# A change to a kernel

A Trainium2 kernel in raw Bass. Each change is traced through the code before it is run; then its result is given, and at the end why.

## The inputs

From the reference program:

~~~python
D_MODEL = 1024
BATCH = 1
SEQ = 512
DEPTH = 2
DEC_BATCH = 8
DEC_SEQ = 1
PAST_LEN = 4096
PAGE_SIZE = 128
A_HEADS = 8
A_NOPE = 64
A_ROPE = 32
A_V = 64
A_Q_LORA = 384
A_KV_LORA = 256
ROPE_BASE = 10000.0
ATT_BLOCK = 128
SM_SCALE = (A_NOPE + A_ROPE) ** -0.5
B_HEADS = 4
B_DK = 128
B_DV = 128
B_CHUNK = 16
C_WIDTH = D_MODEL
C_KERNEL = 3
D_FF = ((8 * D_MODEL // 3 + 127) // 128) * 128
RMS_EPS = 1e-6
N_AB_LAYERS = (DEPTH + 1) // 2
N_C_LAYERS = DEPTH // 2
AB_SPLITS = (A_Q_LORA, A_KV_LORA, A_ROPE, B_HEADS * B_DK, B_HEADS * B_DK, B_HEADS * B_DV, B_HEADS * B_DV)
AB_IN = A_Q_LORA + A_KV_LORA + A_ROPE + 2 * B_HEADS * B_DK + 2 * B_HEADS * B_DV
AB_MIX = A_HEADS * A_V + B_HEADS * B_DV
kernel_name = 'hybrid_mla_hgrn2_shortconv_macaron_step'
_drawn_inputs = setup_inputs
def setup_inputs(seed: int = 0) -> dict:
    key = jax.random.key(seed)
    ks = jax.random.split(key, 24)
    f32 = jnp.float32
    n_pages = PAST_LEN // PAGE_SIZE
    n_pool = (DEC_BATCH * n_pages * 5) // 4
    def w(k, shape, fan_in):
        return jax.random.normal(k, shape, f32) * (fan_in ** -0.5)
    def gain(k, shape):
        return 1.0 + 0.05 * jax.random.normal(k, shape, f32)
    page_table = jax.random.permutation(ks[6], n_pool)[:DEC_BATCH * n_pages].reshape(DEC_BATCH, n_pages).astype(jnp.int32)
    return {
        'x_prompt': jax.random.normal(ks[0], (BATCH, SEQ, D_MODEL), f32),
        'x_sample': jax.random.normal(ks[1], (DEC_BATCH, DEC_SEQ, D_MODEL), f32),
        'cache_ckv': jax.random.normal(ks[2], (N_AB_LAYERS, n_pool, PAGE_SIZE, A_KV_LORA), f32),
        'cache_kpe': jax.random.normal(ks[3], (N_AB_LAYERS, n_pool, PAGE_SIZE, A_ROPE), f32),
        'state_hgrn': 0.5 * jax.random.normal(ks[4], (N_AB_LAYERS, DEC_BATCH, B_HEADS, B_DK, B_DV), f32),
        'state_conv': jax.random.normal(ks[5], (N_C_LAYERS, DEC_BATCH, C_KERNEL - 1, C_WIDTH), f32),
        'page_table': page_table,
        'norm_g': gain(ks[7], (DEPTH, 3, D_MODEL)),
        'final_norm_g': gain(ks[8], (D_MODEL,)),
        'w_ffn_gate': w(ks[9], (DEPTH, 2, D_MODEL, D_FF), D_MODEL),
        'w_ffn_up': w(ks[10], (DEPTH, 2, D_MODEL, D_FF), D_MODEL),
        'w_ffn_down': w(ks[11], (DEPTH, 2, D_FF, D_MODEL), D_FF),
        'w_in_ab': w(ks[12], (N_AB_LAYERS, D_MODEL, AB_IN), D_MODEL),
        'g_q_lora': gain(ks[13], (N_AB_LAYERS, A_Q_LORA)),
        'g_kv_lora': gain(ks[14], (N_AB_LAYERS, A_KV_LORA)),
        'w_uq': w(ks[15], (N_AB_LAYERS, A_Q_LORA, A_HEADS * (A_NOPE + A_ROPE)), A_Q_LORA),
        'w_ukv': w(ks[16], (N_AB_LAYERS, A_KV_LORA, A_HEADS * (A_NOPE + A_V)), A_KV_LORA),
        'hgrn_lower_bound': 0.1 * jax.random.normal(ks[17], (DEPTH + 1, B_HEADS * B_DK), f32),
        'g_hgrn_out': gain(ks[18], (N_AB_LAYERS, B_DV)),
        'w_out_ab': w(ks[19], (N_AB_LAYERS, AB_MIX, D_MODEL), AB_MIX),
        'w_in_c': w(ks[20], (N_C_LAYERS, D_MODEL, 3 * C_WIDTH), D_MODEL),
        'w_conv_c': w(ks[21], (N_C_LAYERS, C_KERNEL, C_WIDTH), C_KERNEL),
        'w_out_c': w(ks[22], (N_C_LAYERS, C_WIDTH, D_MODEL), C_WIDTH),
    }
def setup_inputs(seed=0):
    import zlib
    import numpy as np
    out = dict(_drawn_inputs(seed))
    spreads = {}
    factors = {'cache_ckv': 2.826, 'cache_kpe': 5.191, 'g_q_lora': 8.0}
    for name, (base, spread) in spreads.items():
        noise = np.random.default_rng([zlib.crc32(name.encode()), seed]).standard_normal(out[name].shape)
        drawn = base * np.exp(spread * noise) if base else spread * noise
        out[name] = jnp.asarray(drawn.astype(out[name].dtype))
    for name, factor in factors.items():
        out[name] = (out[name] * factor).astype(out[name].dtype)
    return out
~~~

## The kernel

This version passes the check below. Parts that the changes do not touch are left out, as marked.

~~~python
from contextlib import ExitStack
import numpy as np
import concourse.bass as bass
from concourse import mybir
from concourse.alu_op_type import AluOpType as ALU
F32 = mybir.dt.float32
F32R = mybir.dt.float32r
I32 = mybir.dt.int32
ACT = mybir.ActivationFunctionType
AX = mybir.AxisListType
P = 128
D_MODEL, SEQ, BATCH_D, D_FF = 1024, 512, 8, 2816
NT = SEQ + BATCH_D
HALF = NT // 2
KC = D_MODEL // P
FC = D_FF // P
HEADS, NOPE, ROPE, VDIM, Q_LORA, KV_LORA = 8, 64, 32, 64, 384, 256
QC, CC = Q_LORA // P, KV_LORA // P
BH, DK = 4, 128
CHUNK = 16
PAGE, PAGES, POOL = 128, 32, 320
SM_SCALE = (NOPE + ROPE) ** -0.5
EPS = 1e-6
NEG = -1e30
UNIT = 8 * P
# ... lines 26 to 30 left out
C_CQ, C_CKV, C_KPE, C_F, C_Q, C_I, C_G = 0, 3, 5, 6, 10, 14, 18
UQ_UNITS, UKV_UNITS = 3, 2
# ... lines 33 to 37 left out
U0, G0 = {}, {}
_u = _g = 0
for _name, _units, _groups in PHASES:
    U0[_name], G0[_name] = _u, _g
    _u, _g = _u + _units, _g + _groups
N_UNITS = _u
BLOCKS = SEQ // P
CH_BLK = P // CHUNK
ROWG = 2
RG = P // ROWG
CH_ROW = CH_BLK // ROWG
HG = BH * BLOCKS
JOB = 2
SK = 3
SR = (KV_LORA + ROPE) // SK
S_W = SK * P
RING = 8
COLG = 4
CG = P // COLG
# ... lines 57 to 67 left out
C_IDENT, C_ONES, C_ROPE, C_CAUSAL, C_INTRA, C_CHUNK, C_EPS, C_SEL, C_EVEN, C_ODD, C_DIAG, C_W = 0, 128, 256, 776, 904, 1032, 1036, 1037, 1165, 1166, 1167, 1175
G_NORM, G_FINAL, G_Q, G_KV, G_LB, G_OUT, G_CONV, G_W = 0, 48, 56, 59, 61, 73, 74, 98
def build(nc, dram):
    ctx = ExitStack()
    with ctx:
        sems = {}
        def S(name):
            if name not in sems:
                sems[name] = ctx.enter_context(nc.semaphore(name))
            return sems[name]
# ... lines 78 to 86 left out
        raw = [tile(f"raw{i}", [P, 8, P]) for i in range(3)]
# ... lines 88 to 91 left out
        at_r = top[0]
        r = tile("r", [P, NT])
        cst = tile("cst", [P, C_W])
        gain = tile("gain", [P, G_W])
# ... lines 96 to 98 left out
        k_pe = tile("k_pe", [P, NT])
# ... lines 100 to 108 left out
        def tiles_at(start, *specs):
            out = []
            for name, shape, *dt in specs:
                out.append(tile(name, shape, dt[0] if dt else F32, offset=start))
                start += (int(np.prod(shape[1:])) * 4 + 31) // 32 * 32
            assert start <= nc.sbuf_usable_end, (name, start, nc.sbuf_usable_end)
            return out
# ... lines 116 to 121 left out
        z_i, kd = tiles_at(R(16), ("z_i", [P, BH, NT]), ("kd", [P, BH, SEQ]))
        z_g, ke = tiles_at(R(24), ("z_g", [P, BH, NT]), ("ke", [P, BH, SEQ]))
        st4, st5, st6, st7 = tiles_at(R(28), *[(f"st{i}", [P, BH, P]) for i in range(4, BATCH_D)])
        m_hi, m_lo = tiles_at(R(16), ("m_hi", [P, KC, NT], F32R), ("m_lo", [P, KC, NT], F32R))
        z_q, = tiles_at(R(32), ("z_q", [P, BH, NT]))
# ... lines 127 to 131 left out
        ckv = z_mla[:, QC:QC + CC, :]
# ... lines 133 to 140 left out
        work = R(36)
        kdv0, kdv1, kdv2, att0, att1, att2, v_blk0, v_blk1, s_ring, s_fin, st0, st1, self_row, q_s, own_k, o_lat, decay, p_own_c = tiles_at(
            work, *[(f"kdv{i}", [P, 2, P]) for i in range(3)], *[(f"att{i}", [P, P]) for i in range(3)],
            *[(f"v_blk{i}", [P, CH_ROW, P]) for i in range(2)], ("s_ring", [P, 2 * CH_BLK, P]), ("s_fin", [P, BH, P]),
            *[(f"st{i}", [P, BH, P]) for i in range(2)], ("self_row", [P, CC * P]), ("q_s", [P, BATCH_D, SK, CG]),
            ("own_k", [P, SK, BATCH_D]), ("o_lat", [P, CC, HEADS, BATCH_D]), ("decay", [P, BH, SEQ // CHUNK]),
            ("p_own_c", [P, BATCH_D, BATCH_D]))
        kdv, att, v_blk = [kdv0, kdv1, kdv2], [att0, att1, att2], [v_blk0, v_blk1]
        at_blk = work + 3 * 2 * P * 4 + 3 * P * 4
        st2, st3, v_bd, q_bd = tiles_at(at_blk, ("st2", [P, BH, P]), ("st3", [P, BH, P]), ("v_bd", [P, BATCH_D, P]),
# ... lines 151 to 157 stand in the diff
        mx_p, sum_p, mx_h, mx_m, row_t, weight, shift, row_sum, inv0, inv1, mx_row, f_s, k_s, o_ss, o_fac = tiles_at(
            at_e + COLG * JOB * S_W * 4, ("mx_p", [P, 2, BLOCKS]), ("sum_p", [P, 2, 2, BLOCKS]),
            *[(n, [P, 2]) for n in ("mx_h", "mx_m", "row_t", "weight")], *[(n, [P, 1]) for n in ("shift", "row_sum", "inv0", "inv1")], ("mx_row", [P, CG]),
            ("f_s", [P, BH, BATCH_D]), ("k_s", [P, BH, BATCH_D]),
            ("o_ss", [P, HG + 1]), ("o_fac", [P, HG + 1]))
        s_raw += tiles_at(R(50), *[(f"s_raw{i}", [P, JOB, S_W]) for i in range(COLG, RING)])
# ... lines 164 to 166 left out
        ckv_s, o_sb, mx_rep, p_own0, p_own1, own_s = tiles_at(
# ... lines 168 to 174 left out
        bank = [ctx.enter_context(nc.psum_tensor(f"bank{i}", [P, 512], F32)) for i in range(8)]
        ident = cst[:, C_IDENT:C_IDENT + P]
# ... lines 177 to 181 left out
        def split_hi(n0, step=None):
# ... lines 183 to 188 left out
        def split_lo(n0, step=None):
# ... lines 190 to 192 left out
            nc.vector.tensor_tensor(w_lo[slot][:], raw[slot][:], w_hi[slot][:], ALU.subtract).then_inc(S("w_lo_done"), 1)
# ... lines 194 to 200 left out
        def multiply(slot, g, hi, lo, k0, chunks, first, last, wait_chunk=None):
# ... lines 202 to 213 left out
            nc.tensor.wait_ge(S("w_lo_done"), n + 1)
        def group_free(g):
            nc.tensor.wait_ge(S("drained"), 2 * g - 4)
# ... lines 217 to 236 left out
        def chunk_act(res, d, dd, split=True):
            for hf in range(2):
# ... lines 239 to 242 left out
                if split:
                    nc.scalar.activation(h_hi[:, dd, half[hf]], src, ACT.Copy,
                                         scale=gain[:, bass.ds(G_NORM + 8 * res + dd, 1)]).then_inc(S("h_hi_done"), 1)
# ... lines 246 to 270 left out
                    nc.vector.tensor_copy(t1[:, half[hf]], pair_at(g, hf)).then_inc(S("drained"), 1)
# ... lines 272 to 290 left out
        def o_block(h, b):
            return slice(b * P, (b + 1) * P)
        def tri(b):
            return b * (b + 1) // 2
        score_at = [bank[0][:, 0:P], bank[0][:, P:3 * P], bank[1][:, 0:3 * P], bank[2][:, 0:4 * P]]
        S_BANK, V_BANK, X_BANK, O_BANK = bank[4], bank[5], bank[6], bank[7]
        STATE_SETS = (((0, 0), (1, 0), (2, 0)), ((3, 0), (0, 1), (1, 1)), ((2, 1), (3, 1)))
# ... lines 298 to 307 stand in the diff
            return min(SLOTS, 96 + (t + 1) * (SLOTS - 96) // PROMPT_SLOTS_IN)
        def prompt_at(t):
# ... lines 310 to 324 left out
        GATES = 6
# ... lines 326 to 350 left out
        def _(sp):
            def stream(n_first, n_end):
                with sp.Fori(0, (n_end - n_first) // 3) as i:
                    for k in range(3):
# ... lines 355 to 360 stand in the diff
                if c == 0:
                    sp.dma_start(raw[0][:].rearrange("p c m -> p (c m)"), dram["w"][0]).then_inc(S("w_loaded0"), 16)
            for n in range(1, 3):
                sp.dma_start(raw[n][:].rearrange("p c m -> p (c m)"), dram["w"][n]).then_inc(S(f"w_loaded{n}"), 16)
            sp.dma_start(cst[:], dram["cst"]).then_inc(S("cst_loaded"), 16)
            sp.dma_start(pages[:], dram["pages"]).then_inc(S("pages_loaded"), 16)
            n_mid = U0["uq"] // 3 * 3
            n_cache = -(-(U0["ab_out"] + 3) // 3) * 3
            stream(3, n_mid)
            sp.wait_ge(S("pages_ready"), 1)
# ... lines 371 to 377 stand in the diff
                    if k % 4 == 0:
                        numbers = page_numbers(sp, k, 4)
                    load_job(sp, "s", k, numbers[k % 4])
                if k >= LAG and (k - LAG) % 4 == 3:
# ... lines 382 to 387 stand in the diff
                sp.dma_start(dram["y"][:, n], x[:, n, :]).then_inc(S("y_stored"), 16)
            sp.wait_ge(S("y_stored"), 16 * KC)
        @block.gpsimd
        def _(pool):
            pool.dma_start(conv_st[:], dram["conv_st"]).then_inc(S("conv_st_loaded"), 16)
            pool.wait_ge(S("conv_st_loaded"), 16)
            pool.dma_start(dram["conv_s"][:, :, 0, :], conv_st[:, :, 1, :]).then_inc(S("conv_stored"), 16)
            pool.wait_ge(S("ckv_ready"), CC)
            pool.dma_start(t3[:, 0:SEQ], dram["scan"]).then_inc(S("scan_loaded"), 16)
# ... lines 397 to 402 left out
            def pages_to(end):
                while quads[0] < S_JOBS // COLG and COLG * quads[0] + LAG - 5 < end:
                    numbers = page_numbers(pool, COLG * quads[0], 3)
                    for j in range(3):
                        load_job(pool, "v", COLG * quads[0] + j, numbers[j])
                    quads[0] += 1
# ... lines 409 to 422 left out
            pool.wait_ge(S("o_mm"), HG)
            state_in(2)
            state_in(3)
            pool.memset(q_bd[:], 0.0).then_inc(S("q_cleared"), 1)
            pool.wait_ge(S("o_squared"), HG)
# ... lines 428 to 433 stand in the diff
                pool.dma_start(dram["state_s"][b], st[b][:]).then_inc(S("st_stored"), 16)
            pages_to(after_state(7))
            pool.wait_ge(S("s_step"), BH * BATCH_D)
            for b in range(HALF_B, BATCH_D):
                pool.dma_start(dram["state_s"][b], st[b][:]).then_inc(S("st_stored"), 16)
            pages_to(SLOTS)
            pool.wait_ge(S("s_done"), BATCH_D * QUADS)
            pool.dma_start(w_uv[:], dram["w_uv"]).then_inc(S("w_uv_loaded"), 16)
# ... lines 442 to 449 left out
        def _(act):
            def prefetch(n, step=None):
                if n + 3 < N_UNITS:
                    split_hi(n + 3, step)
# ... lines 454 to 531 left out
            def queries():
                n0, g0 = U0["uq"], G0["uq"]
                for h in range(HEADS):
                    for hf in range(2):
# ... lines 536 to 539 left out
                            act.wait_ge(S("half_done"), 2 * (n0 + 2) + hf + 1)
                        act.activation(q_t[0:NOPE, h, half[hf]], pair(g0 + h, hf)[0:NOPE, :], ACT.Copy).then_inc(S("q_nope"), 1)
                        act.wait_ge(S("drained"), 2 * g0 + n + 1)
# ... lines 543 to 550 stand in the diff
                    if k < S_JOBS and k % JOBS_SEQ == 9:
                        keep_scores(k // JOBS_SEQ, 0)
                    if JOBS_SEQ <= k < S_JOBS + JOBS_SEQ:
                        softmax(k // JOBS_SEQ - 1, k % JOBS_SEQ + 1)
                at_slot[0] = max(at_slot[0], end)
# ... lines 556 to 583 left out
            def hgrn():
                def keep(m):
# ... lines 586 to 588 left out
                    act.activation(kdv[m % 3][:].rearrange("p a d -> p (a d)"), bank[m % 2][:, 0:2 * P], ACT.Copy).then_inc(S("kv_kept"), 1)
                def squared(m):
                    h, b = divmod(m, BLOCKS)
                    act.wait_ge(S("o_kept"), m + 1)
                    act.activation(ke[:, h, o_block(h, b)], kd[:, h, o_block(h, b)], ACT.Square, accum_out=o_ss[:, m:m + 1]) \
# ... lines 594 to 599 stand in the diff
                        keep(m + 2)
                    sample_to(after_hgrn(m, 0))
# ... lines 602 to 634 stand in the diff
                act.wait_ge(S("st_stored"), 16 * BATCH_D)
                for j in range(HEADS // 2):
                    act.wait_ge(S("k_done"), j + 1)
                    for odd in range(2):
                        act.activation(k_t[0:NOPE, 2 * j + odd, :], bank[j][odd * NOPE:(odd + 1) * NOPE, :], ACT.Copy).then_inc(S("k_kept"), 1)
                    act.activation(k_t[NOPE:NOPE + ROPE, 2 * j:2 * j + 2, :],
                                   k_pe[NOPE:NOPE + ROPE, 0:SEQ].unsqueeze(1).to_broadcast([ROPE, 2, SEQ]), ACT.Copy).then_inc(S("k_kept"), 1)
# ... lines 642 to 646 left out
            def prompts():
                def prompt(i, t):
                    if 5 <= t < 9:
# ... lines 650 to 653 left out
                        act.activation(query_block(i, b).rearrange("p a k -> p (a k)"), score_at[b], ACT.Exp,
                                       bias=mx_p[:, 1, b:b + 1], scale=SM_SCALE, accum_out=sum_p[:, i % 2, 0, b:b + 1]) \
# ... lines 656 to 678 left out
            def conv():
                n0, g0 = U0["c"], G0["c"]
                def chunk(j0, count, i):
                    st = None if isinstance(i, int) else Step(i, 3)
                    j = j0
                    jj = j if st is None else j + i
# ... lines 685 to 722 left out
        def _(dve):
            def prefetch(n, step=None):
                if n + 3 < N_UNITS:
                    split_lo(n + 3, step)
# ... lines 727 to 774 left out
            def ab_in():
# ... lines 776 to 783 left out
                def gates(u):
# ... lines 785 to 803 left out
                        dve.tensor_copy(f_s[:], z_f[:, :, SEQ:NT]).then_inc(S("f_kept"), 1)
                        dve.tensor_scalar(k_s[:], z_f[:, :, SEQ:NT], -1.0, 1.0, ALU.mult, ALU.add).then_inc(S("f_kept"), 1)
# ... lines 806 to 811 left out
                        dve.tensor_tensor(t1[pe_rows, :], z_mla[pe_rows, C_KPE, :], cst[pe_rows, C_ROPE:C_ROPE + NT], ALU.mult).then_inc(S("k_pe_step"), 1)
                        dve.tensor_tensor(t2[pe_rows, :], z_mla[sw_rows, C_KPE, :], cst[sw_rows, C_ROPE:C_ROPE + NT], ALU.mult).then_inc(S("k_pe_step"), 1)
                        dve.wait_ge(S("k_pe_step"), 2)
                        dve.tensor_tensor(k_pe[pe_rows, :], t1[pe_rows, :], t2[pe_rows, :], ALU.add).then_inc(S("k_pe_step"), 1)
# ... lines 816 to 827 left out
                    if u == 15:
                        dve.wait_ge(S("f_kept"), 2)
                        dve.tensor_scalar(z_f[:, :, 0:SEQ], z_f[:, :, 0:SEQ], -1.0, 1.0, ALU.mult, ALU.add).then_inc(S("gates_ready"), 1)
                        dve.wait_ge(S("exp_cum"), 1)
                        dve.tensor_copy(decay[:], lgf[:].rearrange(by_chunk, t=CHUNK)[:, :, :, CHUNK - 1]).then_inc(S("gates_ready"), 1)
                    if u in (17, 18):
                        t = (kd, ke)[u - 17]
                        dve.wait_ge(S("gates_ready"), 1)
                        dve.wait_ge(S("exp_cum"), u - 15)
                        dve.tensor_tensor(t[:], z_f[:, :, 0:SEQ], t[:], ALU.mult).then_inc(S("gates_ready"), 1)
                    if u == 19:
# ... lines 839 to 844 stand in the diff
                    prefetch(n0 + u)
                    gates(u)
            def queries():
                n0, g0 = U0["uq"], G0["uq"]
                pe_rows = slice(NOPE, NOPE + ROPE)
                def rotated(n):
                    dve.wait_ge(S("q_moved"), n + 1)
                    h, cols = n // 2, half[n % 2]
                    dve.tensor_tensor(q_t[pe_rows, h, cols], t1[pe_rows, cols], t2[pe_rows, cols], ALU.add).then_inc(S("q_ready"), 1)
                for h in range(HEADS):
                    for hf in range(2):
# ... lines 856 to 860 left out
                        if n >= 2:
                            dve.wait_ge(S("q_ready"), n - 1)
                        dve.tensor_tensor(t1[NOPE:P, half[hf]], pair(g0 + h, hf)[NOPE:P, :],
# ... lines 864 to 886 stand in the diff
                dve.wait_ge(S("q_lat_mm"), 1)
                for c in range(SK):
                    rows = slice(0, min(SR, KV_LORA - c * SR))
                    dve.tensor_copy(q_s[rows, :, c, 0:HEADS].rearrange("p b h -> p h b"),
                                    X_BANK[rows, c * HB:(c + 1) * HB].rearrange("p (h b) -> p h b", h=HEADS)).then_inc(S("q_s_ready"), 1)
# ... lines 892 to 943 left out
            def sample_to(end):
                for k in range(at_slot[0], end):
                    if k == 5:
                        dve.wait_ge(S("own_mm"), 1)
                        dve.tensor_copy(own_s[0:HEADS, :], X_BANK[0:HEADS, 0:BATCH_D]).then_inc(S("own_kept"), 1)
                        dve.tensor_copy(self_row[0:BATCH_D, :], X_BANK[0:BATCH_D, 256:256 + CC * P]).then_inc(S("own_kept"), 1)
                    if k < S_JOBS and k % JOBS_SEQ == 8:
                        half_max(k // JOBS_SEQ, 0)
                    if JOBS_SEQ <= k < S_JOBS + JOBS_SEQ:
                        softmax(k // JOBS_SEQ - 1, k % JOBS_SEQ + 1)
                    if k >= LAG + JOBS_SEQ:
                        result((k - LAG) // JOBS_SEQ - 1, (k - LAG) % JOBS_SEQ + JOBS_SEQ)
                at_slot[0] = max(at_slot[0], end)
            def hgrn():
                chunk_mask = cst[:, C_CHUNK:C_CHUNK + CH_ROW]
                intra = cst[:, C_INTRA:C_INTRA + P].bitcast(I32)
                def masked(m):
# ... lines 961 to 963 left out
                    dve.tensor_tensor(v_blk[m % 2][:], kdv[m % 3][:, 1:2, :].to_broadcast([P, CH_ROW, P]),
                                      chunk_mask.unsqueeze(2).to_broadcast([P, CH_ROW, P]), ALU.mult).then_inc(S("v_blocks"), 1)
                    if m >= 3:
                        dve.wait_ge(S("o_mm"), m - 2)
                    else:
                        dve.wait_ge(S("att_zeroed"), 3)
# ... lines 970 to 975 stand in the diff
                    dve.wait_ge(S("o_odd_kept"), m + 1)
                    dve.scalar_tensor_tensor(kd[:, h, o_block(h, b)], O_BANK[:, 0:P], cst[:, C_EVEN:C_EVEN + 1], z_q[:, h, o_block(h, b)],
                                             op0=ALU.mult, op1=ALU.add).then_inc(S("o_kept"), 1)
                for m in range(HG):
                    h, b = divmod(m, BLOCKS)
# ... lines 981 to 995 left out
                            dve.scalar_tensor_tensor(to, s_ring[:, e % (2 * CH_BLK), :], decay[:, h, CH_BLK * b + c:CH_BLK * b + c + 1],
                                                     kv, op0=ALU.mult, op1=ALU.add).then_inc(S("state_step"), 1)
# ... lines 998 to 1017 stand in the diff
                for n, units_of in enumerate(STATE_SETS):
                    dve.wait_ge(S("kv_mm"), n + 1)
                    for i, (h, late) in enumerate(units_of):
                        if h == 0:
                            dve.wait_ge(S(f"st_loaded{late}"), 16 * HALF_B)
                        for b in range(late * HALF_B, (late + 1) * HALF_B):
                            at = (b - late * HALF_B) * P
                            last = dve.scalar_tensor_tensor(st[b][:, h, :], st[b][:, h, :], f_s[:, h, b:b + 1], bank[i][:, at:at + P],
                                                            op0=ALU.mult, op1=ALU.add)
# ... lines 1027 to 1054 stand in the diff
                dve.wait_ge(S("mix_lo_done"), BH)
                for t in range(BLOCKS):
                    if t < BLOCKS - 1:
                        dve.wait_ge(S("v_mm"), t + 1)
                    else:
                        dve.wait_ge(S("half_done"), 2 * (U0["ukv"] + UKV_UNITS))
                    dve.tensor_copy(v_t[:, t, :], bank[t][:]).then_inc(S("v_kept"), 1)
# ... lines 1062 to 1102 left out
            def conv():
# ... lines 1104 to 1106 left out
                def chunk(j0, count, i):
                    st = None if isinstance(i, int) else Step(i, 3)
                    j = j0
                    jj = j if st is None else j + i
# ... lines 1111 to 1119 left out
                            dve.tensor_tensor(to[:, half[hf]], pair(g + u, hf), r[:, half[hf]], ALU.mult).then_inc(S("drained"), 1)
# ... lines 1121 to 1138 left out
                    dve.wait_ge(S("tap_done"), 6 * jj + 2)
                    dve.scalar_tensor_tensor(y, v_ext[:, 1:1 + SEQ], tap[1], y, op0=ALU.mult, op1=ALU.add).then_inc(S("tap_done"), 1)
                    dve.scalar_tensor_tensor(y_s, conv_st[:, jj, 1, :], tap[1], y_s, op0=ALU.mult, op1=ALU.add).then_inc(S("tap_done"), 1)
                    dve.wait_ge(S("tap_done"), 6 * jj + 4)
                    dve.scalar_tensor_tensor(y, v_ext[:, 2:2 + SEQ], tap[2], y, op0=ALU.mult, op1=ALU.add).then_inc(S("tap_done"), 1)
                    dve.scalar_tensor_tensor(y_s, v_ext[:, 2 + SEQ:2 + NT], tap[2], y_s, op0=ALU.mult, op1=ALU.add).then_inc(S("tap_done"), 1)
                    dve.wait_ge(S("tap_done"), 6 * jj + 6)
                    drain(2, t3)
# ... lines 1147 to 1153 stand in the diff
            logit = [gain[:, G_LB + BH * k:G_LB + BH * (k + 1)] for k in range(3)]
            dve.tensor_tensor(lb[:, 3, :], logit[0], logit[1], ALU.max).then_inc(S("lb_max"), 1)
# ... lines 1156 to 1199 left out
        def _(pe):
# ... lines 1201 to 1388 left out
            def sample_to(end):
                for k in range(at_slot[0], end):
                    if k == 4:
                        own_scores()
                    if k < S_JOBS and k % COLG == COLG - 1:
                        scores(k // COLG)
                    if LAG <= k < LAG + S_JOBS and (k - LAG) % COLG == COLG - 1:
                        values((k - LAG) // COLG)
                    if JOBS_SEQ <= k < S_JOBS + JOBS_SEQ:
                        softmax(k // JOBS_SEQ - 1, k % JOBS_SEQ + 1)
                    if k >= LAG + JOBS_SEQ:
                        result((k - LAG) // JOBS_SEQ - 1, (k - LAG) % JOBS_SEQ + JOBS_SEQ)
                at_slot[0] = max(at_slot[0], end)
            def hgrn():
# ... lines 1403 to 1411 left out
                def outer(m):
# ... lines 1413 to 1415 left out
                    for k in range(ROWG):
                        rows = slice(k * RG, (k + 1) * RG)
                        last = mm(bank[2 + k][:], kdv[m % 3][rows, 0, :], v_blk[m % 2][rows, :, :], start=True, stop=True)
                    last.then_inc(S("state_mm"), 1)
                pe.wait_ge(S("gates_ready"), GATES)
                pe.wait_ge(S("drained"), 2 * (G0["uq"] + HEADS))
                pe.wait_ge(S("q_nope"), 2 * HEADS)
                latent_queries(HEADS - 2)
# ... lines 1424 to 1429 stand in the diff
                    if m + 2 < HG:
                        block_scores(m + 2)
                    sample_to(after_hgrn(m, 0))
                    if m + 1 < HG:
                        outer(m + 1)
                    else:
                        pe.wait_ge(S("state_step"), CH_BLK * HG)
# ... lines 1437 to 1442 stand in the diff
                            c = 2 * j + odd
                            if b or c:
                                cols = slice(b * P + j * CG, b * P + (j + 1) * CG)
                                last = mm(O_BANK[CG * j:CG * (j + 1), odd * P:(odd + 1) * P], qe[:, h, cols],
# ... lines 1447 to 1460 stand in the diff
                        for h in range(BH):
                            last = mm(bank[3][CG * h:CG * (h + 1), 0:P], q_bd[:, h, b * CG:(b + 1) * CG], st[b][:, h, :],
# ... lines 1463 to 1465 left out
                for n, units_of in enumerate(STATE_SETS):
# ... lines 1467 to 1472 left out
                    if n == 2:
                        pe.wait_ge(S("q_spread"), 1)
                        pe.wait_ge(S("s_step"), BH * HALF_B)
                        outputs(0)
                    for u in range(len(units_of)):
# ... lines 1478 to 1494 stand in the diff
                pe.wait_ge(S("ckv_lo_done"), 1)
                pe.wait_ge(S("o_step"), BH + 1)
                w = [(w_hi[(n0 + c) % 3], w_lo[(n0 + c) % 3]) for c in range(CC)]
                for j in range(HEADS // 2):
                    for c in range(CC):
                        out, xh, xl = bank[j][:], ckv_hi[:, c, 0:SEQ], ckv_lo[:, c, 0:SEQ]
# ... lines 1501 to 1594 left out
    both = np.stack([gate, up], axis=1).reshape(-1, P, UNIT)
# ... lines 1596 to 1601 left out
def lay_out(i):
    w_in = i["w_in_ab"][0]
    cuts = np.cumsum([Q_LORA, KV_LORA, ROPE, BH * DK, BH * DK, BH * DK])
    c_q, c_kv, k_pe, q_b, f_b, i_b, g_b = np.split(w_in, cuts, axis=1)
    uq = i["w_uq"][0].reshape(Q_LORA, HEADS, NOPE + ROPE)
    uq = np.concatenate([uq, np.roll(uq[:, :, NOPE:], ROPE // 2, axis=2)], axis=2)
    uq = uq.reshape(QC, P, HEADS, P).transpose(2, 0, 1, 3).reshape(UQ_UNITS, 8, P, P).transpose(0, 2, 1, 3).reshape(UQ_UNITS, P, UNIT)
# ... lines 1609 to 1612 left out
    stream = (ffn_units(i, 0, 0) + [units(t) for t in (c_q, c_kv, rope_columns(k_pe), f_b, q_b, i_b, g_b)] + [uq, ukv]
# ... lines 1614 to 1617 left out
    gain = np.zeros((P, G_W), np.float32)
# ... lines 1619 to 1625 left out
    cst = np.zeros((P, C_W), np.float32)
# ... lines 1627 to 1646 left out
    both = np.concatenate([lat, i["cache_kpe"][0]], axis=2).reshape(POOL, PAGE, SK, SR).transpose(0, 3, 2, 1)
# ... lines 1648 to 1656 left out
OUTS = {"y": (P, KC, NT), "ckv": (P, CC, NT), "k_pe": (ROPE, NT), "state_p": (P, BH, P), "state_s": (BATCH_D, P, BH, P),
# ... lines 1658 to 1664 left out
    dram = {k[3:]: nc.dram_tensor(k, a.shape, mybir.dt.from_np(a.dtype), kind="ExternalInput").ap() for k, a in arrays.items()}
    for k, shape in OUTS.items():
        dram[k] = nc.dram_tensor(f"out_{k}", shape, F32, kind="ExternalOutput").ap()
    build(nc, dram)
    got = run_bass_kernel_spmd(nc, [arrays], core_ids=[0]).results[0]
    y, ckv, k_pe, state_p, state_s, conv_p, conv_s = (got[f"out_{k}"] for k in OUTS)
    y = y.transpose(2, 1, 0).reshape(NT, D_MODEL)
    ckv = ckv.transpose(2, 1, 0).reshape(NT, KV_LORA)
    k_pe = k_pe.T
# ... lines 1674 to 1678 left out
~~~

## The check

Each version is built for the chip and then run in the instruction-level simulator with its race detector on. The run must end, and the outputs must be finite and agree with the reference within bounds. A version can fail by a data race, a semaphore race, a deadlock, NaN or inf, wrong values, a read of memory that it has not written, or a refusal by the build. The simulator fills memory that was never written with NaN and refuses most reads of bytes that still belong to an earlier tile.

## Change 1, to the kernel above

~~~diff
--- before.py
+++ after.py
@@ -151,7 +151,9 @@
                                         ("q_bd", [P, BH, BATCH_D * CG]))
         assert 2 * BH * P == 2 * CH_ROW * P and BATCH_D * P + BH * BATCH_D * CG == 2 * CH_BLK * P
         st = [st0, st1, st2, st3, st4, st5, st6, st7]
-        kv_pad, ks_t, os_sb = tiles_at(work, ("kv_pad", [P, 2, BH, CG]), ("ks_t", [P, P]), ("os_sb", [P, P]))
+        kv_pad, = tiles_at(at_blk + (2 * CH_ROW + 12) * P * 4, ("kv_pad", [P, 2, BH, CG]))
+        os_sb, = tiles_at(work, ("os_sb", [P, P]))
+        ks_t, vs_t = tiles_at(at_r, ("ks_t", [P, P]), ("vs_t", [P, P]))
         k_t, prob = tiles_at(work, ("k_t", [P, HEADS, SEQ]), ("prob", [P, 10, P]))
         assert (HEADS * SEQ + 10 * P) * 4 <= 23040 and work + 23040 + 5632 <= R(50)
         s_raw = tiles_at(at_e, *[(f"s_raw{i}", [P, JOB, S_W]) for i in range(COLG)])
@@ -298,10 +300,12 @@
         HALF_B = BATCH_D // 2
         def after_hgrn(m, part):
             return 4 * m + part + 1
+        def after_norm(n):
+            return 64 + n + 1
         def after_state(u):
-            return 65 + u + 1
-        def after_norm(n):
-            return 73 + n + 1
+            return 72 + u + 2
+        def after_sample_norm(n):
+            return 81 + n + 1
         def after_kv(s):
             return 84 + s
         def after_prompt(t):
@@ -355,6 +359,9 @@
                         sp.wait_ge(S("w_lo_done"), 3 * i + (n_first + k - 2))
                         sp.dma_start(raw[k][:].rearrange("p c m -> p (c m)"), dram["w"][3 * i + (n_first + k)]) \
                             .then_inc(S(f"w_loaded{k}"), 16)
+            def load(n):
+                sp.wait_ge(S("w_lo_done"), n - 2)
+                sp.dma_start(raw[n % 3][:].rearrange("p c m -> p (c m)"), dram["w"][n]).then_inc(S(f"w_loaded{n % 3}"), 16)
             sp.dma_start(gain[:], dram["gain"]).then_inc(S("gain_loaded"), 16)
             for c in range(0, KC, 2):
                 sp.dma_start(x[:, c:c + 2, :], dram["x"][:, c:c + 2, :]).then_inc(S(f"x_loaded{c}"), 16)
@@ -371,7 +378,9 @@
             numbers = page_numbers(sp, 0, COLG)
             for k in range(COLG):
                 load_job(sp, "s", k, numbers[k])
-            stream(n_mid, n_cache)
+            stream(n_mid, n_cache - 3)
+            load(n_cache - 3)
+            load(n_cache - 2)
             sp.wait_ge(S("half_done"), 2 * U0["ukv"])
             for k in range(COLG, S_JOBS + LAG):
                 if k < S_JOBS:
@@ -382,6 +391,7 @@
                     if k - LAG == RING - 1:
                         sp.wait_ge(S("q_lat_mm"), 1)
                     load_job(sp, "v", k - LAG, page_numbers(sp, k - LAG, 1)[0])
+            load(n_cache - 1)
             stream(n_cache, N_UNITS)
             for n in range(KC):
                 sp.wait_ge(S("y_ready"), n + 1)
@@ -428,6 +438,7 @@
             for b in range(HALF_B, BATCH_D):
                 state_in(b)
             pool.dma_start(dram["state_p"], s_fin[:]).then_inc(S("s_fin_stored"), 16)
+            pages_to(after_norm(7))
             pages_to(after_state(3))
             pool.wait_ge(S("s_step"), BH * HALF_B)
             for b in range(HALF_B):
@@ -543,8 +554,8 @@
                         if n >= 2:
                             act.wait_ge(S("q_ready"), n - 1)
                         act.activation(t2[NOPE:NOPE + ROPE, half[hf]], t1[NOPE + ROPE:P, half[hf]], ACT.Copy).then_inc(S("q_moved"), 1)
-                    if h in (2, 5, 7):
-                        prefetch(n0 + (2, 5, 7).index(h))
+                    if h in (2, 5):
+                        prefetch(n0 + (2, 5).index(h))
             at_slot = [0]
             def sample_to(end):
                 for k in range(at_slot[0], end):
@@ -594,6 +605,8 @@
                         .then_inc(S("o_squared"), 1)
                 keep(0)
                 keep(1)
+                act.wait_ge(S("kv_turned"), 1)
+                act.activation(ks_t[:], O_BANK[:, 0:P], ACT.Copy).then_inc(S("ks_kept"), 1)
                 for m in range(HG):
                     h, b = divmod(m, BLOCKS)
                     if m + 2 < HG:
@@ -602,33 +615,39 @@
                     if m:
                         squared(m - 1)
                     sample_to(after_hgrn(m, 1))
+                    if m == 3:
+                        prefetch(U0["uq"] + UQ_UNITS - 1)
                     act.wait_ge(S("o_mm"), m + 1)
                     act.activation(z_q[:, h, o_block(h, b)], O_BANK[:, P:2 * P], ACT.Copy, scale=cst[:, C_ODD:C_ODD + 1]) \
                         .then_inc(S("o_odd_kept"), 1)
                     sample_to(after_hgrn(m, 3))
                 squared(HG - 1)
+                def norm_factors(cols, n):
+                    act.wait_ge(S("o_squared"), cols.stop)
+                    act.activation(o_fac[:, cols], o_ss[:, cols], ACT.Ln, bias=cst[:, C_EPS:C_EPS + 1], scale=1.0 / DK).then_inc(S("o_log"), 1)
+                    act.wait_ge(S("o_log"), n)
+                    act.activation(o_fac[:, cols], o_fac[:, cols], ACT.Exp, scale=-0.5).then_inc(S("o_factor"), 1)
+                norm_factors(slice(0, HG), 1)
+                for h in range(BH):
+                    sample_to(after_norm(h))
+                act.wait_ge(S("o_turned_back"), BH)
+                for h in range(BH):
+                    act.wait_ge(S("o_step"), h + 1)
+                    act.activation(m_hi[:, BH + h, 0:SEQ], z_q[:, h, 0:SEQ], ACT.Copy).then_inc(S("mix_hi_done"), 1)
+                    sample_to(after_norm(BH + h))
                 act.wait_ge(S("q_cleared"), 1)
                 act.activation(q_bd[:, :, 0:BATCH_D * CG:CG + 1], z_q[:, :, SEQ:NT], ACT.Copy).then_inc(S("q_spread"), 1)
-                act.wait_ge(S("kv_turned"), 1)
-                act.activation(ks_t[:], bank[0][:, 0:P], ACT.Copy).then_inc(S("ks_kept"), 1)
                 for u in range(-1, BATCH_D):
                     sample_to(after_state(u))
                 act.wait_ge(S("os_mm"), 1)
                 act.activation(os_sb[:], bank[3][:, 0:P], ACT.Copy).then_inc(S("os_kept"), 1)
                 act.wait_ge(S("os_kept"), 1)
-                act.activation(ks_t[:], os_sb[:], ACT.Square, accum_out=o_ss[:, HG:HG + 1]).then_inc(S("o_squared"), 1)
-                act.wait_ge(S("o_squared"), HG + 1)
-                act.activation(o_fac[:], o_ss[:], ACT.Ln, bias=cst[:, C_EPS:C_EPS + 1], scale=1.0 / DK).then_inc(S("o_log"), 1)
-                act.wait_ge(S("o_log"), 1)
-                act.activation(o_fac[:], o_fac[:], ACT.Exp, scale=-0.5).then_inc(S("o_factor"), 1)
-                sample_to(after_norm(1))
-                for h in range(BH):
-                    sample_to(after_norm(2 + h))
-                act.wait_ge(S("o_turned_back"), BH + 1)
-                for h in range(BH):
-                    act.wait_ge(S("o_step"), h + 2)
-                    act.activation(m_hi[:, BH + h, :], z_q[:, h, :], ACT.Copy).then_inc(S("mix_hi_done"), 1)
-                    sample_to(after_norm(6 + h))
+                act.activation(q_bd[:, 0, 0:P], os_sb[:], ACT.Square, accum_out=o_ss[:, HG:HG + 1]).then_inc(S("o_squared"), 1)
+                norm_factors(slice(HG, HG + 1), 2)
+                sample_to(after_sample_norm(0))
+                act.wait_ge(S("o_step"), BH + 1)
+                act.activation(m_hi[:, BH:2 * BH, SEQ:NT], z_q[:, :, SEQ:NT], ACT.Copy).then_inc(S("mix_hi_done"), 1)
+                sample_to(after_sample_norm(1))
             def keys():
                 act.wait_ge(S("k_pe_step"), 3)
                 act.wait_ge(S("s_fin_stored"), 16)
@@ -839,6 +858,33 @@
                         dve.wait_ge(S("silus"), 1)
                         dve.tensor_scalar(z_q[:, :, SEQ:NT], z_q[:, :, SEQ:NT], DK ** -0.5, None, ALU.mult).then_inc(S("gates_ready"), 1)
                         dve.scalar_tensor_tensor(qe, qe, DK ** -0.5, lgf[:], op0=ALU.mult, op1=ALU.mult).then_inc(S("gates_ready"), 1)
+                    if u == 20:
+                        own_rows()
+                    if u == 21:
+                        state_rows()
+                def own_rows():
+                    own = slice(SEQ, NT)
+                    dve.wait_ge(S("ckv_stored"), 16)
+                    dve.wait_ge(S("ckv_ready"), CC)
+                    dve.wait_ge(S("k_pe_step"), 3)
+                    dve.wait_ge(S("gates_ready"), GATES)
+                    dve.tensor_copy(ckv_s[:], ckv[:, :, own]).then_inc(S("q_s_ready"), 1)
+                    for chunk, row, c, at in ((0, 0, 0, 0), (0, 32, 0, 32), (0, 64, 0, 64), (0, 96, 1, 0), (1, 0, 1, 32),
+                                              (1, 32, 1, 64), (1, 64, 2, 0), (1, 96, 2, 32)):
+                        dve.tensor_copy(own_k[at:at + 32, c, :], ckv[row:row + 32, chunk, own]).then_inc(S("own_k_ready"), 1)
+                    dve.tensor_copy(own_k[NOPE:NOPE + ROPE, SK - 1, :], k_pe[NOPE:NOPE + ROPE, own]).then_inc(S("own_k_ready"), 1)
+                    dve.wait_ge(S("q_s_ready"), 1)
+                    dve.wait_ge(S("own_k_ready"), 9)
+                    dve.memset(q_s[:], 0.0).then_inc(S("att_cleared"), 1)
+                    dve.memset(own_s[:], NEG).then_inc(S("att_cleared"), 1)
+                    dve.memset(p_own_c[:], 0.0).then_inc(S("att_cleared"), 1)
+                def state_rows():
+                    dve.wait_ge(S("f_kept"), 2)
+                    dve.wait_ge(S("drained"), 2 * (g0 + C_I + BH))
+                    dve.memset(kv_pad[:], 0.0).then_inc(S("pad_step"), 1)
+                    dve.wait_ge(S("pad_step"), 1)
+                    dve.tensor_copy(kv_pad[:, 0, :, 0:BATCH_D], k_s[:]).then_inc(S("pad_step"), 1)
+                    dve.tensor_copy(kv_pad[:, 1, :, 0:BATCH_D], z_i[:, :, SEQ:NT]).then_inc(S("pad_step"), 1)
                 factor_ready(READS["ab"])
                 for u in range(AB_UNITS):
                     drain(u)
@@ -864,23 +910,12 @@
                                           cst[NOPE:P, C_ROPE + hf * HALF:C_ROPE + (hf + 1) * HALF], ALU.mult).then_inc(S("drained"), 1)
                         if n:
                             rotated(n - 1)
-                    if h in (2, 5, 7):
-                        prefetch(n0 + (2, 5, 7).index(h))
+                    if h in (2, 5):
+                        prefetch(n0 + (2, 5).index(h))
                 rotated(2 * HEADS - 1)
             at_slot = [0]
             def sample_queries():
-                dve.wait_ge(S("ckv_stored"), 16)
-                dve.tensor_copy(ckv_s[:], ckv[:, :, SEQ:NT]).then_inc(S("q_s_ready"), 1)
-                own = slice(SEQ, NT)
-                for chunk, row, c, at in ((0, 0, 0, 0), (0, 32, 0, 32), (0, 64, 0, 64), (0, 96, 1, 0), (1, 0, 1, 32),
-                                          (1, 32, 1, 64), (1, 64, 2, 0), (1, 96, 2, 32)):
-                    dve.tensor_copy(own_k[at:at + 32, c, :], ckv[row:row + 32, chunk, own]).then_inc(S("own_k_ready"), 1)
-                dve.tensor_copy(own_k[NOPE:NOPE + ROPE, SK - 1, :], k_pe[NOPE:NOPE + ROPE, own]).then_inc(S("own_k_ready"), 1)
-                dve.wait_ge(S("q_s_ready"), 1)
-                dve.wait_ge(S("own_k_ready"), 9)
-                dve.memset(q_s[:], 0.0).then_inc(S("att_cleared"), 1)
-                dve.memset(own_s[:], NEG).then_inc(S("att_cleared"), 1)
-                dve.memset(p_own_c[:], 0.0).then_inc(S("att_cleared"), 1)
+                dve.wait_ge(S("q_ready"), 2 * HEADS)
                 dve.wait_ge(S("att_cleared"), 3)
                 dve.tensor_copy(q_s[NOPE:NOPE + ROPE, :, SK - 1, 0:HEADS].rearrange("p b h -> p h b"), q_t[NOPE:NOPE + ROPE, :, SEQ:NT]) \
                     .then_inc(S("q_s_ready"), 1)
@@ -970,6 +1005,8 @@
                     dve.copy_predicated(att[m % 3][:], intra, bank[m % 2][:, 2 * P:3 * P]).then_inc(S("att_masked"), 1)
                 masked(0)
                 masked(1)
+                dve.wait_ge(S("kv_turned"), 1)
+                dve.tensor_copy(vs_t[:], V_BANK[:, 0:P]).then_inc(S("vs_kept"), 1)
                 sample_queries()
                 def evacuated(m):
                     h, b = divmod(m, BLOCKS)
@@ -998,20 +1035,30 @@
                     sample_to(after_hgrn(m, 1))
                     if m + 2 < HG:
                         masked(m + 2)
+                    if m == 3:
+                        prefetch(U0["uq"] + UQ_UNITS - 1)
                     sample_to(after_hgrn(m, 2))
                     if b == BLOCKS - 1:
                         dve.wait_ge(S("state_step"), CH_BLK * (m + 1))
                         dve.tensor_copy(s_fin[:, h, :], s_ring[:, (CH_BLK * (m + 1)) % (2 * CH_BLK), :]).then_inc(S("final_kept"), 1)
                     sample_to(after_hgrn(m, 3))
                 evacuated(HG - 1)
+                dve.wait_ge(S("o_factor"), 1)
+                dve.wait_ge(S("o_kept"), HG)
+                for h in range(BH):
+                    o_h = kd[:, h, :].rearrange("p (b v) -> p b v", b=BLOCKS)
+                    dve.tensor_tensor(o_h, o_h, o_fac[:, BLOCKS * h:BLOCKS * (h + 1)].unsqueeze(2).to_broadcast([P, BLOCKS, P]), ALU.mult) \
+                        .then_inc(S("o_scaled"), 1)
+                    sample_to(after_norm(h))
+                for h in range(BH):
+                    dve.wait_ge(S("o_turned_back"), h + 1)
+                    dve.scalar_tensor_tensor(z_q[:, h, 0:SEQ], bank[h][:], gain[:, G_OUT:G_OUT + 1], z_g[:, h, 0:SEQ],
+                                             op0=ALU.mult, op1=ALU.mult).then_inc(S("o_step"), 1)
+                    sample_to(after_norm(BH + h))
                 dve.wait_ge(S("o_mm"), HG)
-                dve.memset(kv_pad[:], 0.0).then_inc(S("pad_step"), 1)
-                dve.wait_ge(S("pad_step"), 1)
-                dve.tensor_copy(kv_pad[:, 0, :, 0:BATCH_D], k_s[:]).then_inc(S("pad_step"), 1)
-                dve.tensor_copy(kv_pad[:, 1, :, 0:BATCH_D], z_i[:, :, SEQ:NT]).then_inc(S("pad_step"), 1)
-                dve.wait_ge(S("kv_turned"), 1)
                 dve.wait_ge(S("final_kept"), BH)
-                dve.tensor_tensor(v_bd[:], bank[1][:, 0:P].unsqueeze(1).to_broadcast([P, BATCH_D, P]),
+                dve.wait_ge(S("vs_kept"), 1)
+                dve.tensor_tensor(v_bd[:], vs_t[:].unsqueeze(1).to_broadcast([P, BATCH_D, P]),
                                   cst[:, C_DIAG:C_DIAG + BATCH_D].unsqueeze(2).to_broadcast([P, BATCH_D, P]), ALU.mult).then_inc(S("v_spread"), 1)
                 sample_to(after_state(-1))
                 unit = 0
@@ -1027,28 +1074,19 @@
                             last.then_inc(S("s_step"), 1)
                         sample_to(after_state(unit))
                         unit += 1
-                dve.wait_ge(S("o_factor"), 1)
+                dve.wait_ge(S("o_factor"), 2)
                 dve.tensor_scalar(os_sb[:], os_sb[:], o_fac[:, HG:HG + 1], None, ALU.mult).then_inc(S("o_scaled"), 1)
-                for h in range(BH):
-                    o_h = kd[:, h, :].rearrange("p (b v) -> p b v", b=BLOCKS)
-                    dve.tensor_tensor(o_h, o_h, o_fac[:, BLOCKS * h:BLOCKS * (h + 1)].unsqueeze(2).to_broadcast([P, BLOCKS, P]), ALU.mult) \
-                        .then_inc(S("o_scaled"), 1)
-                sample_to(after_norm(1))
-                dve.wait_ge(S("silus"), 2)
-                dve.wait_ge(S("o_turned_back"), 1)
+                sample_to(after_sample_norm(0))
+                dve.wait_ge(S("o_turned_back"), BH + 1)
+                dve.wait_ge(S("q_spread"), 1)
                 dve.scalar_tensor_tensor(z_q[:, :, SEQ:NT], O_BANK[:, 0:P].rearrange("p (h b) -> p h b", h=BH)[:, :, 0:BATCH_D],
                                          gain[:, G_OUT:G_OUT + 1], z_g[:, :, SEQ:NT], op0=ALU.mult, op1=ALU.mult).then_inc(S("o_step"), 1)
-                for h in range(BH):
-                    dve.wait_ge(S("o_turned_back"), h + 2)
-                    dve.scalar_tensor_tensor(z_q[:, h, 0:SEQ], bank[h][:], gain[:, G_OUT:G_OUT + 1], z_g[:, h, 0:SEQ],
-                                             op0=ALU.mult, op1=ALU.mult).then_inc(S("o_step"), 1)
-                    sample_to(after_norm(2 + h))
                 dve.wait_ge(S("st_stored"), 16 * BATCH_D)
                 dve.wait_ge(S("o_step"), BH + 1)
+                dve.wait_ge(S("mix_hi_done"), BH + 1)
                 for h in range(BH):
-                    dve.wait_ge(S("mix_hi_done"), h + 1)
                     dve.tensor_tensor(m_lo[:, BH + h, :], z_q[:, h, :], m_hi[:, BH + h, :], ALU.subtract).then_inc(S("mix_lo_done"), 1)
-                    sample_to(after_norm(6 + h))
+                sample_to(after_sample_norm(1))
             def keys():
                 for h in range(HEADS):
                     sample_to(after_kv(h))
@@ -1147,7 +1185,7 @@
                     dve.wait_ge(S("drained"), 2 * (gg + 3))
                     dve.tensor_tensor(t1[:], t3[:], t2[:], ALU.mult).then_inc(S("c_gated"), 1)
                     prefetch(n + 2, st)
-                    dve.wait_ge(S("mix_hi_done"), jj + BH + 1)
+                    dve.wait_ge(S("mix_hi_done"), jj + BH + 2)
                     dve.tensor_tensor(m_lo[:, jj, :], t1[:], m_hi[:, jj, :], ALU.subtract).then_inc(S("mix_lo_done"), 1)
                 over(dve, C_PEEL, KC, 1, chunk)
             dve.wait_ge(S("gain_loaded"), 16)
@@ -1424,6 +1462,10 @@
                 latent_queries(HEADS - 1)
                 block_scores(0)
                 block_scores(1)
+                pe.wait_ge(S("pad_step"), 3)
+                for i in range(2):
+                    last = nc.tensor.transpose((O_BANK, V_BANK)[i][:, 0:P], kv_pad[:, i].rearrange("p h b -> p (h b)"), ident)
+                last.then_inc(S("kv_turned"), 1)
                 outer(0)
                 for m in range(HG):
                     h, b = divmod(m, BLOCKS)
@@ -1437,6 +1479,9 @@
                     sample_to(after_hgrn(m, 1))
                     if m:
                         pe.wait_ge(S("o_kept"), m)
+                    else:
+                        pe.wait_ge(S("ks_kept"), 1)
+                        pe.wait_ge(S("vs_kept"), 1)
                     mm(O_BANK[:, 0:2 * P], att[m % 3][:], kdv[m % 3][:, 1:2, :].to_broadcast([P, 2, P]), start=True, stop=False)
                     for odd in range(2):
                         for j in range(COLG):
@@ -1447,14 +1492,18 @@
                                           s_ring[:, (CH_BLK * m + c) % (2 * CH_BLK), :], start=False, stop=odd == 1)
                     last.then_inc(S("o_mm"), 1)
                     sample_to(after_hgrn(m, 3))
-                pe.wait_ge(S("pad_step"), 3)
                 pe.wait_ge(S("kv_kept"), HG)
                 pe.wait_ge(S("att_masked"), HG)
-                for i in range(2):
-                    last = nc.tensor.transpose(bank[i][:, 0:P], kv_pad[:, i].rearrange("p h b -> p (h b)"), ident)
-                last.then_inc(S("kv_turned"), 1)
+                for h in range(BH):
+                    pe.wait_ge(S("o_scaled"), h + 1)
+                    for b in range(BLOCKS):
+                        last = nc.tensor.transpose(bank[h][:, b * P:(b + 1) * P], kd[:, h, o_block(h, b)], ident)
+                    last.then_inc(S("o_turned_back"), 1)
+                    sample_to(after_norm(h))
+                for h in range(BH):
+                    sample_to(after_norm(BH + h))
                 sample_to(after_state(-1))
-                pe.wait_ge(S("ks_kept"), 1)
+                pe.wait_ge(S("o_step"), BH)
                 pe.wait_ge(S("v_spread"), 1)
                 def outputs(late):
                     for b in range(late * HALF_B, (late + 1) * HALF_B):
@@ -1478,17 +1527,10 @@
                         sample_to(after_state(3 * n + u))
                 pe.wait_ge(S("s_step"), BH * BATCH_D)
                 outputs(1)
-                for h in range(-1, BH):
-                    pe.wait_ge(S("o_scaled"), h + 2)
-                    if h < 0:
-                        last = nc.tensor.transpose(O_BANK[:, 0:P], os_sb[:], ident)
-                    else:
-                        for b in range(BLOCKS):
-                            last = nc.tensor.transpose(bank[h][:, b * P:(b + 1) * P], kd[:, h, o_block(h, b)], ident)
-                    last.then_inc(S("o_turned_back"), 1)
-                    sample_to(after_norm(1 if h < 0 else 2 + h))
-                for h in range(BH):
-                    sample_to(after_norm(6 + h))
+                pe.wait_ge(S("o_scaled"), BH + 1)
+                nc.tensor.transpose(O_BANK[:, 0:P], os_sb[:], ident).then_inc(S("o_turned_back"), 1)
+                sample_to(after_sample_norm(0))
+                sample_to(after_sample_norm(1))
             def keys():
                 n0 = U0["ukv"]
                 unit_ready(n0 + UKV_UNITS - 1)
~~~

### Trace

1. Hunks in order:
 - Tiles: `kv_pad` moves to `at_blk + (2 * CH_ROW + 12) * P * 4`, `os_sb` goes to `work`, and `ks_t` plus a new `vs_t` go to `at_r`.
 - Slots: `after_norm` becomes 65..72, `after_state(-1..7)` 73..81, `after_sample_norm` 82, 83.
 - SP: a `load(n)` helper; `load(n_cache - 1)` comes after the job loop.
 - Pool: an extra `pages_to(after_norm(7))`.
 - ACT: third uq `prefetch` at `m == 3`; `ks_t` kept from `O_BANK`; prompt norm before the states, sample norm after; `mix_hi_done` reaches 5.
 - DVE: `own_rows` at u 20, `state_rows` at u 21, `vs_t` kept from `V_BANK`, norm reordered, `silus` wait dropped, conv wait raised.
 - PE: `kv_pad` transposes before `outer(0)`, prompt transposes before the states, one sample transpose at the end.

2. `kv_pad` bytes. CH_ROW is 4, so v_blk takes 8P floats and `s_ring` starts at `at_blk + 8P*4`. The new offset is 20P, which is `s_ring` slots 12 and 13; the size is 2*4*32 = 256 floats = 2P. The chunk states of m=0 are read from slots 1..7. Slots 12 and 13 are first due in m=1, and DVE has already passed `dve.wait_ge(S("kv_turned"), 1)`. PE waits for `pad_step` 3, which is the memset and two copies. `state_rows` waits for `f_kept` and for `drained` through `C_I + BH`, so k_s and z_i are ready. Closed.

3. `ks_t`, `vs_t` on top of `r`. Could a drain still read `r`? PE passes `pe.wait_ge(S("drained"), 2 * (G0["uq"] + HEADS))` before the transposes, and both writers wait for `kv_turned`. Every AB and uq drain is therefore behind them. The last readers are the state matmuls (`ks_t`) and the `v_bd` product (`vs_t`). `at_r` may have another user in the left-out overlay lines; those cannot be settled from the print.

4. Banks of the early transposes. `O_BANK` and `V_BANK` are written after `drained` and `q_nope` reach their uq totals. ACT reads only O, DVE only V. PE's first `O_BANK` product waits at m=0 for `ks_kept` and `vs_kept`. Value matmuls begin at slot LAG + 3, behind those waits: m=0 has run only slots 0 and 1 by then, and SP's `(k - LAG) % 4 == 3` pairs with quads of jobs. Is there a cycle? ACT needs keep(0), keep(1); DVE needs masked(0), masked(1); PE has issued both block_scores first and waits only for `pad_step`. `outer(0)` then uses v_blocks from masked(0). No cycle. PSUM reads by VectorE and ScalarE are legal as the Trainium skill's PSUM page states.

5. Weights. Does postponing `load(n_cache - 1)` starve anyone? The stream divides by 3, so N_UNITS should be a multiple of 3. AB is 22, uq 3, ukv 2, ab_out 8, conv 24 + 8: 67 in all, plus 4F. That needs F ≡ 2 mod 3, which fits 44 + 24 = 68. Then uq = 90, ukv = 93, ab_out = 95, n_cache = 99 (inferred, since PHASES is left out).
 - `stream(90, 96)` loads 90..95.
 - `load(96)` and `load(97)` wait for `w_lo_done` 94 and 95, reached by splits 93 and 94 at h = 2 and 5.
 - `load(98)` waits for 96, the split of unit 95, now at m = 3. Before the job loop that would hold SP back from the score pages, so its place after the loop fits. Unit 98 is split by `prefetch(95)`, in ab_out, after the prompts. SP needs no ab_out work to end its job loop. Closed under that count.
 - `prefetch(92)` at m=3 reuses slot 2, whose uq matmuls are done.

6. Slot order across engines. hgrn ends at 64. PE transposes head h after `o_scaled` h+1 and then runs slot norm(h); DVE scales h and then runs norm(h); ACT runs norm(0..3) and only then waits for `o_turned_back` 4. PE reaches 4 needing slots up to norm(2) alone, which ACT has issued. For heads 4+h, ACT waits for `o_step` h+1, which DVE issues after slot norm(4+h-1), and ACT has issued that too. No cycle.

7. Pool. `pages_to(72)` follows the `o_squared` HG wait, and ACT's `squared(HG - 1)` precedes slot 64, so it is met. `pages_to(77)` covers slots needed before `s_step` 16: unit 3 needs slots through `after_state(2)` = 76. `pages_to(81)` covers unit 7, which needs 80. The state stores wait for `s_step` 16 and 32 behind these page loads, so DVE's `st_stored` wait ends.

8. Early prompt norm. PE writes banks 0..3 after `kv_kept`, `att_masked` and `state_step` are full. DVE reads bank h after `o_turned_back` h+1. PE waits for `o_step` BH before the state matmuls and `outputs` touch banks 0..3. m_hi heads 4..7 lie at R(20..24), over `kd`; ACT waits for all four `o_turned_back`. The sample part of z_q is overwritten only after `q_spread`. `q_bd[:, 0, 0:P]` is scratch after `os_mm`, when both `outputs` have run.

9. The dropped `silus` 2 wait. Is z_g ordered? ACT's silus were issued in ab_in, and DVE waits for `o_factor` 1, a much later ACT instruction. The Trainium skill's TensorE page describes ACT as a strict FIFO, and the kernel itself signals groups through the `last` instruction. The wait is redundant.

10. Counts. `o_squared` 16 then 17; `o_log` 1, 2; `o_factor` 1, 2; `o_scaled` 4 then 5; `o_turned_back` 4 then 5; `o_step` 5 in total, as keys expects. `mix_hi_done` has 4 + 1, so conv's `jj + BH + 2` is right for jj = 0 and 7. `norm_factors` waits between its Ln and Exp, covering the same-engine read after write that the Trainium skill's VectorE page warns about.

11. `own_rows` at u=20. own_k and p_own_c lie beside `decay`, already live from u=15. `ckv_s` and `own_s` have a left-out start address; if they lay over h or `r`, unit 21 would be hit. Nothing printed shows that. `q_ready` 16 is now explicit before q_s reads q_t.

12. `os_sb` takes the first P floats of kdv0. It is written after `os_mm`, when all kdv reads are done, and k_t overwrites it only after `k_done`, behind the last transpose on PE.

13. Weighing: no printed line yields a fault. The riskiest accesses are `ks_t`/`vs_t` over `r`, closed by the `drained` wait in front of `kv_turned`, and the early `own_rows` writes, closed only partly by `gates_ready`. The forecast is a pass, with doubt left for the hidden overlays.

Verdict before the run: it passes the check (chance of passing: 72 in 100).

### Result

The version passed the check. It also gave the right result on a Trainium2 chip.

## Why change 1 passed

A near version failed with a data race:

~~~text
PsumBankConflict: PSUM bank conflict (core 0): DVE READ(bank7) and the earlier Activation READ(bank7) both use PSUM bank 7, partitions 0-31, and nothing orders them: the earlier instruction is Activation instruction #315 and engine DVE is only synchronized with Activation instructions through #314.
Prior Instruction I-5512 : ACT Activation wait:S[kv_turned]>=1 out=[dt.float32@sb_ks_t_132_set:[[128, 128], [1, 128]]] in=[dt.float32@bank7_set:[[512, 128], [1, 128]], 0, 1, 0] func=ActivationFunctionType.Copy  update:S[ks_kept]++1
[cut]
~~~

From that version to this one:

~~~diff
--- before.py
+++ after.py
@@ -916,4 +916,5 @@
             at_slot = [0]
             def sample_queries():
+                dve.wait_ge(S("q_ready"), 2 * HEADS)
                 dve.wait_ge(S("att_cleared"), 3)
                 dve.tensor_copy(q_s[NOPE:NOPE + ROPE, :, SK - 1, 0:HEADS].rearrange("p b h -> p h b"), q_t[NOPE:NOPE + ROPE, :, SEQ:NT]) \
@@ -1006,5 +1007,5 @@
                 masked(1)
                 dve.wait_ge(S("kv_turned"), 1)
-                dve.tensor_copy(vs_t[:], O_BANK[:, P:2 * P]).then_inc(S("vs_kept"), 1)
+                dve.tensor_copy(vs_t[:], V_BANK[:, 0:P]).then_inc(S("vs_kept"), 1)
                 sample_queries()
                 def evacuated(m):
@@ -1185,5 +1186,5 @@
                     dve.tensor_tensor(t1[:], t3[:], t2[:], ALU.mult).then_inc(S("c_gated"), 1)
                     prefetch(n + 2, st)
-                    dve.wait_ge(S("mix_hi_done"), jj + BH + 1)
+                    dve.wait_ge(S("mix_hi_done"), jj + BH + 2)
                     dve.tensor_tensor(m_lo[:, jj, :], t1[:], m_hi[:, jj, :], ALU.subtract).then_inc(S("mix_lo_done"), 1)
                 over(dve, C_PEEL, KC, 1, chunk)
@@ -1464,5 +1465,5 @@
                 pe.wait_ge(S("pad_step"), 3)
                 for i in range(2):
-                    last = nc.tensor.transpose(O_BANK[:, i * P:(i + 1) * P], kv_pad[:, i].rearrange("p h b -> p (h b)"), ident)
+                    last = nc.tensor.transpose((O_BANK, V_BANK)[i][:, 0:P], kv_pad[:, i].rearrange("p h b -> p (h b)"), ident)
                 last.then_inc(S("kv_turned"), 1)
                 outer(0)
~~~

The easiest place to break is the early turn of `kv_pad`. ACT and DVE each copy one of its two results out of PSUM, and both are released by the same `kv_turned` increment, so nothing orders the two reads. The line that keeps them apart is `nc.tensor.transpose((O_BANK, V_BANK)[i][:, 0:P], ...)`, matched by DVE's `dve.tensor_copy(vs_t[:], V_BANK[:, 0:P])`. ACT reads bank 7 and DVE reads bank 5.

The near version put both results in `O_BANK`, at columns 0 to 127 and 128 to 255. Its run stopped with a `PsumBankConflict`: a DVE read of bank7 against the earlier ACT read I-5512 (`out` `ks_t`, update `ks_kept`), on partitions 0-31. The DVE instruction's text is cut; it is likely the `vs_t` copy.

The deciding rule is in the message and in the Trainium skill's PSUM page: two engines may not use one bank and quadrant unordered, reads and disjoint columns included.

Later writers are held too. At `m == 0` PE waits for `ks_kept` and `vs_kept` before the first `O_BANK` product. `values` cannot reach `V_BANK` earlier, because its condition needs a slot of at least LAG + 3 and only slots 0 and 1 have been passed.

The trace in hindsight. The forecast was right. Step 4 decided it: "ACT reads only O, DVE only V", with the `ks_kept` and `vs_kept` waits before reuse. It did not state that two reads alone would conflict, and step 13 ranked the overlay on `r` and the `own_rows` writes as riskier. Steps 3 and 11 left doubts about `at_r`, `ckv_s` and `own_s`, whose overlays are left out; the passing run shows no fault there. Step 5 rested on an inferred PHASES count (uq = 90, `n_cache` = 99), and the run ended, so the later `load(n_cache - 1)` starves nothing. Step 8 relied on `R(...)` spacing that is not printed.

To carry over. When one semaphore increment releases two engines to copy results out of PSUM, check that the results lie in different banks or quadrants, or that one copy waits for the other; separate columns and read-only access are not enough.
